# A change to a kernel

A Trainium2 kernel in Tile for eight cores. Each change is traced through the code before it is run; then its result is given, and at the end why.

## The inputs

From the reference program:

~~~python
D_MODEL = 1024
BATCH = 1
SEQ = 256
DEPTH = 4
GRID_W = 64
CTX_LEN = 256
N_MIXERS = 3
N_HEADS = 16
HEAD_DIM = D_MODEL // N_HEADS
WIN_H = 8
WIN_W = 16
CONV_W = 3
POOL_WINDOWS = (2, 4, 8, 16)
N_POOL_GROUPS = len(POOL_WINDOWS)
POOL_GC = D_MODEL // N_POOL_GROUPS
D_FF = ((8 * D_MODEL // 3 + 255) // 256) * 256
N_MOD = 6
EPS = 1e-6
N_LAYERS_A = (DEPTH + 2) // 3
N_LAYERS_B = (DEPTH + 1) // 3
N_LAYERS_C = DEPTH // 3
kernel_name = "hybrid_natten_shortconv_pool_dit"
_drawn_inputs = setup_float32
def setup_float32(seed: int = 0) -> dict:
    key = jax.random.key(0)
    ks = jax.random.split(key, 20)
    D, F = D_MODEL, D_FF
    f32 = jnp.float32
    def nrm(k, shape, s):
        return jax.random.normal(k, shape, f32) * s
    return {
        "x": nrm(ks[0], (BATCH, SEQ, D), 1.0),
        "c": nrm(ks[1], (BATCH, D), 1.0),
        "ctx": nrm(ks[2], (BATCH, CTX_LEN, D), 1.0),
        "c_ctx": nrm(ks[3], (D,), 1.0),
        "adaln_w": nrm(ks[4], (DEPTH, D, N_MOD * D), 0.5 * D ** -0.5),
        "adaln_b": nrm(ks[5], (DEPTH, N_MOD * D), 0.02),
        "norm_mix_g": 1.0 + nrm(ks[6], (DEPTH, D), 0.05),
        "norm_ffn_g": 1.0 + nrm(ks[7], (DEPTH, D), 0.05),
        "ffn_w1": nrm(ks[8], (DEPTH, D, F), D ** -0.5),
        "ffn_w3": nrm(ks[9], (DEPTH, D, F), D ** -0.5),
        "ffn_w2": nrm(ks[10], (DEPTH, F, D), F ** -0.5),
        "na_w_qkv": nrm(ks[11], (N_LAYERS_A, D, 3 * D), D ** -0.5),
        "na_w_o": nrm(ks[12], (N_LAYERS_A, D, D), D ** -0.5),
        "na_rpb": nrm(ks[13], (N_LAYERS_A, N_HEADS, 2 * WIN_H - 1, 2 * WIN_W - 1), 0.2),
        "sc_w_in": nrm(ks[14], (N_LAYERS_B, D, 3 * D), D ** -0.5),
        "sc_conv_w": nrm(ks[15], (N_LAYERS_B, CONV_W, D), CONV_W ** -0.5),
        "sc_w_out": nrm(ks[16], (N_LAYERS_B, D, D), D ** -0.5),
        "pool_w": nrm(ks[17], (N_LAYERS_C, N_POOL_GROUPS, POOL_GC, POOL_GC), POOL_GC ** -0.5),
        "pool_scale": 1.0 + nrm(ks[18], (N_LAYERS_C, D), 0.1),
        "final_g": 1.0 + nrm(ks[19], (D,), 0.05),
    }
def setup_float32(seed=0):
    import zlib
    import numpy as np
    out = dict(_drawn_inputs(seed))
    spreads = {}
    factors = {'na_rpb': 8.0}
    for name, (base, spread) in spreads.items():
        noise = np.random.default_rng([zlib.crc32(name.encode()), seed]).standard_normal(out[name].shape)
        drawn = base * np.exp(spread * noise) if base else spread * noise
        out[name] = __import__('jax').numpy.asarray(drawn.astype(out[name].dtype))
    for name, factor in factors.items():
        out[name] = (out[name] * factor).astype(out[name].dtype)
    return out
def setup_inputs():
    return {k: jnp.asarray(v).astype(jnp.bfloat16) for k, v in setup_float32(0).items()}
~~~

## The kernel

This version passes the check below. Parts that the changes do not touch are left out, as marked.

~~~python
from concourse import mybir
import concourse.bass as bass
BF = mybir.dt.bfloat16
F32 = mybir.dt.float32
AL = mybir.AluOpType
AF = mybir.ActivationFunctionType
AX = mybir.AxisListType
GROUP = [list(range(8))]
S8 = ("core_a", "core_b", "hbm")
EPS = 1e-6
RS2 = (16 / 5) ** 2
T = 256
WINDOW = 4
NB = {"x": 2, "c": 2, "x0": 1, "x1": 1}
# ... lines 15 to 20 left out
def input_shard_spec():
    return {
# ... lines 23 to 34 left out
        "sc_conv_w": (None, None, S8),
        "sc_w_out": (None, None, S8),
        "pool_w": (None, ("core_a", "core_b"), None, "hbm"),
# ... lines 38 to 49 stand in the diff
    def act(self, shape, tag, dtype=F32, bufs=None):
        self.n += 1
        kw = {} if bufs is None else {"bufs": bufs}
        return self.ac.tile(shape, dtype, name=f"{tag}_{self.n}", tag=tag, **kw)
# ... lines 54 to 70 stand in the diff
        cc.wait_inc(r, inc, acquire=[out[:]])
    def gbuf(self, kind, s, t):
        self.n += 1
        w = 128 if kind in ("Go", "Z") else 130 + shifts(t)
        hs, ht = home(s, t)
        tag = "G2" if kind == "Gf" else kind
        return self.ex.tile([128, 8, w], BF, name=f"{kind}{s}_{self.n}", tag=f"{tag}{ht}_{hs}", bufs=2 if tag in ("Gm", "G2") else 1)
    def wdma(self, out, in_):
        i = self.nc.sync.dma_start(out=out, in_=in_)
        if len(self.wq) >= WINDOW:
            self.tc.add_manual_dep(i.ins, self.wq[-WINDOW].ins.name,
                                   mybir.DependencyInfo(mybir.DependencyClass.Sync, mybir.DependencyReason.DATA), reason="window")
        self.wq.append(i)
    def setup(self):
# ... lines 85 to 87 left out
        V = cst.tile([28, 128], BF, name="vecs")
        self.adw = {}
# ... lines 90 to 103 left out
        V2 = cst.tile([9, 128], BF, name="vecs2")
        q.dma_start(out=V2[0:4, :], in_=ins["norm_ffn_g"][:, :])
        q.dma_start(out=V2[4:5, :], in_=ins["final_g"][:].unsqueeze(0))
        q.dma_start(out=V2[5:8, :], in_=ins["sc_conv_w"][0])
        q.dma_start(out=V2[8:9, :], in_=ins["pool_scale"][0:1, :])
        self.V2 = V2
        self.W["qkv0"].update(self.load_cols("wqkv0", ins["na_w_qkv"][0], 2, (0, 2)))
        idf = cst.tile([128, 128], F32, name="idf")
        nc.gpsimd.memset(idf[:], 0.0)
        nc.gpsimd.affine_select(out=idf[:], in_=idf[:], compare_op=AL.not_equal, fill=1.0, base=0,
                                pattern=[[-1, 128]], channel_multiplier=1)
# ... lines 115 to 117 left out
        idb = cst.tile([128, 128], BF, name="idb")
        nc.vector.tensor_copy(idb[:], idf[:])
# ... lines 120 to 123 left out
        self.idf, self.idb, self.ones = idf, idb, ones
        th = cst.tile([128, 2], F32, name="cth")
        nc.scalar.activation(th[:], cT[:], AF.Tanh, scale=0.5)
        hc = cst.tile([128, 2], F32, name="chalf")
        nc.vector.tensor_scalar(hc[:], cT[:], 0.5, None, AL.mult)
        sc = cst.tile([128, 2], BF, name="silu_c")
        nc.vector.scalar_tensor_tensor(sc[:], th[:], 1.0, hc[:], AL.add, AL.mult)
# ... lines 131 to 163 stand in the diff
            d[j] = self.wt.tile([128, 1024], BF, name=f"adw{l}_{j}", tag="adw", bufs=8)
# ... lines 165 to 186 stand in the diff
                g = self.VT if jj == 1 else self.VT2
                nc.vector.tensor_scalar(A[:, jj, :], M[:, jj, :], 1.0, g[:, l:l + 1], AL.add, AL.mult)
        if j0 <= 5 < j1:
# ... lines 190 to 195 stand in the diff
            for h in range(parts):
                n = 8 // parts
                self.wdma(t[j][:, n * h:n * h + n, :], src[128 * n * h:128 * n * (h + 1), bass.ds(self.pid * 128 + j * 1024, 128)].rearrange("(k p) c -> p k c", p=128))
        return t
    def load_o(self, name, src):
        t = self.wt.tile([128, 8, 128], BF, name=name, tag="wo", bufs=2)
        for h in range(4):
            self.wdma(t[:, 2 * h:2 * h + 2, :], src[256 * h:256 * h + 256].rearrange("(k p) c -> p k c", p=128))
        return t
    def load_ffn(self, l):
# ... lines 206 to 209 left out
        for h in range(8):
            for w, nm in ((w1, "ffn_w1"), (w3, "ffn_w3")):
                self.wdma(w[:, h, :], self.ins[nm][l, 128 * h:128 * h + 128])
# ... lines 213 to 217 left out
    def bias_consts(self):
# ... lines 219 to 221 left out
        for half, dr0 in ((0, 5), (1, 4)):
            src = bass.AP(tensor=h[:, :, :, :].tensor, offset=dr0 * 31 - 48, ap=[[1, 64], [465, 4], [1, 219]])
            self.wdma(raw[half * 64:(half + 1) * 64], src)
        self.mask = mask = self.cst.tile([128, 64], BF, name="wmask")
        nc.gpsimd.memset(mask[:], 0.0)
        for half in range(2):
            m = mask[half * 64:(half + 1) * 64]
            nc.gpsimd.affine_select(out=m[:, 0:48], in_=m[:, 0:48], compare_op=AL.is_ge, fill=-1e30,
                                    base=-55, pattern=[[1, 48]], channel_multiplier=1)
            nc.gpsimd.affine_select(out=m[:, 16:64], in_=m[:, 16:64], compare_op=AL.is_ge, fill=-1e30,
                                    base=54, pattern=[[-1, 48]], channel_multiplier=-1)
        flip = self.cst.tile([128, 128], BF, name="flip")
        nc.gpsimd.memset(flip[:], 0.0)
        for half in range(2):
            fs = flip[:, half * 64:(half + 1) * 64]
            nc.gpsimd.affine_select(out=fs, in_=fs, compare_op=AL.not_equal, fill=1.0, base=-63 - 64 * half,
# ... lines 238 to 248 stand in the diff
        nc.gpsimd.iota(self.df[:], pattern=[[-128, 2], [1, T]], base=0, channel_multiplier=-1, allow_small_or_imprecise_dtypes=True)
        self.ed = cst.tile([128, 2, 8], F32, name="pm_e")
        for i, (b, st) in enumerate(((0, 1), (8, -1))):
            nc.gpsimd.iota(self.ed[:, i, :], pattern=[[st, 8]], base=b, channel_multiplier=0, allow_small_or_imprecise_dtypes=True)
    def pool_scalars(self):
        nc, cst = self.nc, self.cst
        vp = nc.vector.partition_id()
        self.grp = vp // 2
        tab = cst.tile([128, 4, 4], F32, name="pm_tab")
        for w in range(4):
            h = float(1 << w)
            for i, v in enumerate((h, 1 - h, 2 * h, 0.5 / h)):
                nc.gpsimd.memset(tab[:, w, i:i + 1], v)
        self.tab = tab
    def pool_matrix(self):
        nc, cst = self.nc, self.cst
        self.pm_h = h = cst.tile([128, 4], F32, name="pm_h")
        nc.vector.tensor_copy(h[:].unsqueeze(1), self.tab[:, bass.ds(self.grp, 1), :])
        self.PM = cst.tile([128, 2, T], BF, name="PM")
        cnt = cst.tile([128, 2, 8], F32, name="pm_c")
        self.pm_i = inv = cst.tile([128, T], F32, name="pm_i")
        nc.vector.tensor_scalar(cnt[:], self.ed[:], h[:, 0:1], h[:, 2:3], AL.add, AL.min)
# ... lines 271 to 287 stand in the diff
            hs, ht = home(s, t)
            P = self.ex.tile([128, 130 + shifts(t)], BF, name=f"P{l}{half}{s}{t}", tag=f"P{ht}_{hs}", bufs=2)
            if shifts(t):
                self.nc.vector.tensor_copy(P[:, 128:130], self.M[l][:, 3 * half, :])
            out.append(P)
        return out
    def norm_a(self, s, t, P, scale):
# ... lines 295 to 311 stand in the diff
        nt = len(G)
        m = self.act([128, nt], "rs_m", bufs=4)
# ... lines 314 to 340 stand in the diff
        ps = self.psum([128, len(G), 130], "mm")
        for t, g in enumerate(G):
# ... lines 343 to 348 stand in the diff
    def shift(self, ps, s, M=128, scale=None):
        c = 128 + si_of(s)
        b = self.act([128, 1], "b", bufs=12)
        if scale is None:
            self.nc.scalar.copy(b[0:M, :], ps[0:M, 0, c:c + 1])
        else:
            self.nc.scalar.activation(b[0:M, :], ps[0:M, 0, c:c + 1], AF.Copy, scale=scale)
        return b
    def qk(self, ps, R, s, nm):
        nc = self.nc
# ... lines 359 to 391 stand in the diff
        out = {}
        tiles = {}
        for t in range(2):
            for h in range(2):
                hs = slice(h * 64, (h + 1) * 64)
                key = (h, t) if nb == 2 else h
                if key not in tiles:
                    tiles[key] = self.psum([128, 2, T], "mm")
                S = tiles[key]
                for j, kv in enumerate(kvs):
                    b = lbias is not None and j == 0
                    slot = S[:, j if nb == 2 else t, :]
                    nc.tensor.matmul(slot, lhsT=q[hs, t * 128:(t + 1) * 128], rhs=kv["k"][hs, :], start=True, stop=not b)
                    if b:
# ... lines 406 to 463 stand in the diff
        self.exch(G, o, "R p f -> S p R f", "repeat", s)
    def out_proj(self, w, gate, s, t):
# ... lines 466 to 472 stand in the diff
        self.nc.vector.scalar_tensor_tensor(xn[:], ps, gate, self.xT[s, t], AL.mult, AL.add)
        self.xT[s, t] = xn[:]
    def ffn(self, l, s, G):
        nc, nb = self.nc, NB[s]
        w1, w3, w2 = self.W[f"f{l}"]
        rows = (128, 128, 96)
        own = s if nb == 2 else "xc"[int(s[1])]
        a = [self.act([128, nb, 128], f"a{i}_{own}", BF, bufs=1) for i in range(3)]
# ... lines 481 to 629 stand in the diff
        for k in kinds:
            for t in range(NB[s]):
                G = self.gbuf(k, s, t)
# ... lines 633 to 663 stand in the diff
                    return
                yield from self.attend(s, l, [d, kv["c"]] if s == "x" else [d], l // 3 if s == "x" else None)
# ... lines 666 to 720 stand in the diff
        self.W["o1"] = self.load_o("wout", self.ins["sc_w_out"][0])
    def load1f(self):
        self.W["f1"] = self.load_ffn(1)
    def load2(self):
        self.load_adaln(2, 0, 6)
        self.W["pw"] = self.cst.tile([128, 2, 128], BF, name="pw")
        self.wdma(self.W["pw"][:], self.ins["pool_w"][0, 0].rearrange("(k p) c -> p k c", p=128))
        self.W["f2"] = self.load_ffn(2)
    def load3(self):
        self.load_adaln(3, 0, 6)
        self.W["qkv3"] = self.load_cols("wqkv1", self.ins["na_w_qkv"][1], 4, (1, 2, 0))
        self.W["o3"] = self.load_o("wo1", self.ins["na_w_o"][1])
        self.W["f3"] = self.load_ffn(3)
    def run(self):
        nc, cst, ins = self.nc, self.cst, self.ins
        self.dst, self.W, self.kv, self.Go, self.Z = {}, {}, {}, {}, {}
        self.M = [cst.tile([128, 6, 2], F32, name=f"M{l}") for l in range(4)]
        self.A = [cst.tile([128, 6, 2], F32, name=f"A{l}") for l in range(4)]
        self.modr = {k: self.ex.tile([128, 8, n * 2], F32, name=f"modr{k[0]}_{k[1]}")
                     for k, n in (((0, 0), 2), ((0, 2), 4), ((1, 0), 6), ((2, 0), 6), ((3, 0), 6))}
        self.chan("m", self.modr.values(), ring=72)
        self.setup()
        self.load_adaln(0, 2, 6)
# ... lines 744 to 763 stand in the diff
            tc.psum_pool(name="ps", bufs=1) as ps:
        E = mybir.EngineType
        with tc.manual_schedule(engines={E.PE, E.Activation, E.DVE, E.Pool}):
            K(tc, ins, outs, (cst, wt, ex, ac, ps)).run()
~~~

## The check

Each version is built for the chip and then run in the instruction-level simulator with its race detector on. The run must end, and the outputs must be finite and agree with the reference within bounds. A version can fail by a data race, a semaphore race, a deadlock, NaN or inf, wrong values, a read of memory that it has not written, or a refusal by the build. The simulator fills memory that was never written with NaN and refuses most reads of bytes that still belong to an earlier tile. Tile gives a tile its slot at its first write; tiles of one tag take their slots in the order in which the code first writes them, while other ready work may be reordered; a deadlock over slots is found when the kernel is built. The race detector takes semaphore waits and drains, with what follows from them, as order. Queue order serves between TensorE's matmuls and transposes, except in the row-tile case below; on another engine it does not order a compute instruction's write after an earlier compute instruction's read, whatever the distance. It also counts as data races, when nothing orders them, two engines on one PSUM bank and 32-partition quadrant, reads included; two matmuls from different row tiles of one tiling mode into one bank and quadrant; and two Pool instructions in which different Q7 cores both read or both write the same 16 partitions, the cores being counted from each operand's start partition. A wait on an engine's compute instruction covers its earlier compute instructions. Most reads of SBUF or PSUM bytes last written under another tensor's name are refused, padding included.

## Change 1, to the kernel above

~~~diff
--- before.py
+++ after.py
@@ -38,12 +38,27 @@
         "pool_scale": (None, S8),
         "final_g": (S8,),
     }
+def chain(a, b):
+    yield from a
+    return (yield from b)
+def both(*gens):
+    out, live = [None] * len(gens), list(enumerate(gens))
+    while live:
+        for i, g in list(live):
+            try:
+                next(g)
+            except StopIteration as e:
+                out[i] = e.value
+                live.remove((i, g))
+                continue
+            yield
+    return out
 class K:
     def __init__(self, tc, ins, outs, pools):
         self.tc, self.nc, self.ins, self.outs = tc, tc.nc, ins, outs
         self.cst, self.wt, self.ex, self.ac, self.ps = pools
         self.n = 0
-        self.pending, self.cc, self.sems, self.wq = {}, {}, {}, []
+        self.cc, self.sems, self.wq, self.open = {}, {}, [], None
     def psum(self, shape, tag, dtype=F32):
         self.n += 1
         return self.ps.tile(shape, dtype, name=f"{tag}_{self.n}", tag=tag, bufs={"mm": 4, "big": 2, "msc": 2}[tag])
@@ -54,17 +69,24 @@
     def raw(self, t):
         return t[:].bitcast(mybir.dt.int32)
     def chan(self, stream, outs, ring=None):
-        self.pending[stream] = (list(outs), ring or len(outs))
+        self.shut(True)
+        outs = list(outs)
+        block = self.tc.collective(replica_groups=GROUP, shared_outs=[t[:] for t in outs], sems=ring or len(outs), stream=stream)
+        cc = block.__enter__()
+        self.open = stream, block, cc, outs
+        self.cc[stream] = cc
+        self.sems[stream] = list(cc.sems)[-len(outs):]
+    def shut(self, wait):
+        if self.open:
+            _, block, cc, outs = self.open
+            if wait:
+                cc.wait_entry_barrier(synchronizes=[t[:] for t in outs])
+            block.__exit__(None, None, None)
+            self.open = None
     def exch(self, out, src, pattern, kind, stream):
-        pend = self.pending.pop(stream, None)
-        if pend is None:
-            self.send(self.cc[stream], out, src, pattern, kind, stream)
-            return
-        outs, n = pend
-        with self.tc.collective(replica_groups=GROUP, shared_outs=[t[:] for t in outs], sems=n, stream=stream) as cc:
-            self.cc[stream] = cc
-            self.sems[stream] = list(cc.sems)[-len(outs):]
-            self.send(cc, out, src, pattern, kind, stream)
+        self.send(self.cc[stream], out, src, pattern, kind, stream)
+        if self.open and self.open[0] == stream:
+            self.shut(False)
     def send(self, cc, out, src, pattern, kind, stream):
         r = self.sems[stream].pop(0)
         inc = cc.remote_dma_broadcast_einops(self.raw(out), self.raw(src), remote_sem=r, **{kind: pattern})
@@ -131,33 +153,34 @@
         self.sc = sc
         self.pool_consts()
         self.pool_scalars()
-        self.adaln(0, self.adw[0], 0, 2)
         self.xT = {}
-        self.VT = self.vectors(V, 28)
-        self.residual_in("c")
+        self.V = V
     def residual_in(self, s):
         nc = self.nc
         pt = self.psum([128, 2, 128], "msc", BF)
         for t in range(2):
             nc.tensor.transpose(pt[:, t, :], self.xl[s][:, t, :], self.idb[:])
+        yield
         for t in range(2):
             xt = self.act([128, 128], f"xT{t}_{s}", bufs=3)
             nc.vector.tensor_copy(xt[:], pt[:, t, :])
             self.xT[s, t] = xt[:]
-    def xin(self):
-        self.residual_in("x")
+            yield
     def vectors(self, V, n):
         nc, cst = self.nc, self.cst
         vps = self.psum([128, n], "msc", BF)
         nc.tensor.transpose(vps[:], V[:, :], self.idb[0:n, 0:n])
+        yield
         VT = cst.tile([128, n], F32, name=f"VT{n}")
         nc.vector.tensor_copy(VT[:], vps[:])
         return VT
     def vec2(self):
-        self.VT2 = self.vectors(self.V2, 9)
+        self.VT2 = yield from self.vectors(self.V2, 9)
+        yield
         self.taps = self.cst.tile([128, 3, 128], BF, name="taps")
         for i in range(3):
             self.nc.vector.tensor_scalar(self.taps[:, i, :], self.idb[:], self.VT2[:, 5 + i:6 + i], None, AL.mult)
+        yield
     def load_adaln(self, l, a, b):
         d = self.adw.setdefault(l, {})
         for j in range(a, b):
@@ -165,22 +188,29 @@
             for h in range(1 if l == 0 else 2):
                 n = 1024 if l == 0 else 512
                 self.wdma(d[j][:, h * n:(h + 1) * n], self.ins["adaln_w"][l, :, j * 1024 + h * n:j * 1024 + (h + 1) * n])
-    def adaln(self, l, adw, j0, j1):
-        nc, n = self.nc, (j1 - j0) * 2
+    def adaln(self, l, j0, j1):
+        nc, n, adw = self.nc, (j1 - j0) * 2, self.adw[l]
         ps = self.psum([128, 8, n], "msc")
         for c in range(8):
             for j in range(j0, j1):
                 nc.tensor.matmul(ps[:, c, (j - j0) * 2:(j - j0) * 2 + 2], lhsT=adw[j][:, c * 128:(c + 1) * 128],
                                  rhs=self.sc[:], start=True, stop=True)
+        yield
         snd = self.ex.tile([128, 8, n], F32, name=f"mods{l}_{j0}")
         nc.vector.tensor_copy(snd[:], ps[:])
         rcv = self.modr[(l, j0)]
         self.exch(rcv, snd, "R p S f -> S p R f", "rearrange", "m")
+        yield
+        if (l, j0) == (0, 0):
+            self.VT = yield from self.vectors(self.V, 28)
+            yield
     def adaln_recv(self, l, j0, j1):
         nc, rcv, M = self.nc, self.modr[(l, j0)], self.M[l]
         nc.vector.tensor_reduce(M[:, j0:j1, :].rearrange("p j s -> p (j s)"), rcv[:].rearrange("p r n -> p n r"), axis=AX.X, op=AL.add)
+        yield
         for s in range(2):
             nc.vector.tensor_tensor(M[:, j0:j1, s], M[:, j0:j1, s], self.VT[:, 4 + l * 6 + j0:4 + l * 6 + j1], AL.add)
+        yield
         A = self.A[l]
         for jj in (1, 4):
             if j0 <= jj < j1:
@@ -190,6 +220,19 @@
             nc.vector.tensor_scalar(A[:, 5, :], M[:, 5, :], 0.5, None, AL.mult)
         if l == 2 and j0 <= 2 < j1:
             nc.vector.tensor_scalar(A[:, 2, :], M[:, 2, :], self.VT2[:, 8:9], None, AL.mult)
+        yield
+    def adalns(self):
+        yield from self.adaln(0, 0, 2)
+        yield from self.adaln_recv(0, 0, 2)
+        yield "first"
+        yield from self.vec2()
+        yield from self.adaln(0, 2, 6)
+        yield from self.adaln_recv(0, 2, 6)
+        yield "r0"
+        for l in (1, 2, 3):
+            yield from self.adaln(l, 0, 6)
+            yield from self.adaln_recv(l, 0, 6)
+            yield f"r{l}"
     def load_cols(self, name, src, parts, js=(0, 1, 2)):
         t = {j: self.wt.tile([128, 8, 128], BF, name=f"{name}{j}", tag=f"w3x{j}", bufs=2) for j in js}
         for j in js:
@@ -238,11 +281,14 @@
                                     pattern=[[1, 64]], channel_multiplier=1)
         self.flip = flip
         self.B = self.cst.tile([128, 4, 6, 64], BF, name="rpbT")
-    def bias(self, lhs):
-        for lh in lhs:
+    def biases(self):
+        for lh in range(4):
             r = self.raw_b[:, lh, :]
             win = bass.AP(tensor=r.tensor, offset=r.offset, ap=[list(r.ap[0]), [31, 6], [1, 64]])
             self.nc.vector.tensor_tensor(self.B[:, lh], win, self.mask[:].unsqueeze(1).to_broadcast([128, 6, 64]), AL.add)
+            yield
+            if lh == 1:
+                yield from self.pool_matrix()
     def pool_consts(self):
         nc, cst = self.nc, self.cst
         self.df = cst.tile([128, 2, T], F32, name="pm_d")
@@ -271,17 +317,21 @@
         nc.vector.tensor_copy(inv[:, 8:T - 8], h[:, 3:4].to_broadcast([128, T - 16]))
         nc.vector.reciprocal(inv[:, 0:8], cnt[:, 0, :])
         nc.vector.reciprocal(inv[:, T - 8:T], cnt[:, 1, :])
+        yield
+        for t in range(2):
+            yield from self.pool_rows(t)
     def pool_rows(self, t):
         nc, h, inv = self.nc, self.pm_h, self.pm_i
         a = self.act([128, T], "pm_a", bufs=1)
         b = self.act([128, T], "pm_b", bufs=1)
         nc.vector.scalar_tensor_tensor(a[:], self.df[:, t, :], h[:, 0:1], inv[:], AL.is_le, AL.mult)
+        yield
         nc.vector.scalar_tensor_tensor(b[:], self.df[:, t, :], h[:, 1:2], a[:], AL.is_ge, AL.mult)
+        yield
         d, e = t * 128, (1 - t) * 128
         nc.vector.tensor_tensor(self.PM[:, t, d:d + 128], b[:, d:d + 128], self.idf[:], AL.subtract)
         nc.vector.tensor_copy(self.PM[:, t, e:e + 128], b[:, e:e + 128])
-    def pm1(self): self.pool_rows(0)
-    def pm2(self): self.pool_rows(1)
+        yield
     def norm_prep(self, l, half, s):
         out = []
         for t in range(NB[s]):
@@ -295,17 +345,21 @@
         nc, xT = self.nc, self.xT[s, t]
         sq = self.act([128, 128], "xsq", BF, bufs=4)
         nc.scalar.activation(sq[:], xT, AF.Square)
+        yield
         if scale is not None:
             nc.vector.tensor_scalar(P[:, 0:128], xT, scale, None, AL.mult)
+            yield
         return sq
     def norm_send(self, kind, s, t, P, sq):
         nc = self.nc
         pss = self.psum([128, 1], "msc")
         nc.tensor.matmul(pss[:], lhsT=sq[:], rhs=self.ones[:], start=True, stop=True)
+        yield
         c = 128 + shifts(t)
         nc.vector.tensor_scalar(P[:, c:c + 2].bitcast(F32), pss[:], RS2 / 1024, RS2 * EPS / 8, AL.mult, AL.add)
         G = self.dst[s, kind].pop(0)
         self.exch(G, P, "R p f -> S p R f", "repeat", s)
+        yield
         return G
     def rs_col(self, G):
         nc, I32 = self.nc, mybir.dt.int32
@@ -314,27 +368,36 @@
         for t, g in enumerate(G):
             c = 128 + shifts(t)
             nc.vector.tensor_reduce(m[:, t:t + 1], g[:, :, c:c + 2].bitcast(F32).rearrange("p r t -> p t r"), axis=AX.X, op=AL.add)
+            yield
         yi = self.act([128, nt], "rs_y", I32, bufs=4)
         nc.vector.tensor_scalar(yi[:], m[:].bitcast(I32), -0.5, float(0x5F3759DF), AL.mult, AL.add)
+        yield
         y = yi[:].bitcast(F32)
         q = self.act([128, nt], "rs_q", bufs=4)
         nc.vector.tensor_tensor(q[:], y, y, AL.mult)
+        yield
         v = self.act([128, nt], "rs_v", bufs=4)
         nc.vector.scalar_tensor_tensor(v[:], q[:], -1.0, m[:], AL.mult, AL.mult)
+        yield
         p = self.act([128, nt], "rs_p", bufs=4)
         nc.vector.scalar_tensor_tensor(p[:], v[:], 4.2, v[:], AL.add, AL.mult)
+        yield
         p2 = self.act([128, nt], "rs_p2", bufs=4)
         nc.vector.scalar_tensor_tensor(p2[:], p[:], 7.0, v[:], AL.add, AL.mult)
+        yield
         rs = self.act([128, nt], "rs", bufs=6)
         nc.vector.scalar_tensor_tensor(rs[:], p2[:], 7.0, y, AL.add, AL.mult)
+        yield
         return rs
     def rs_row(self, rs):
         nc, nt = self.nc, rs.shape[1]
         rp = self.psum([128, nt, 128], "msc")
         for t in range(nt):
             nc.tensor.matmul(rp[:, t, :], lhsT=rs[:, t:t + 1].to_broadcast([128, 128]), rhs=self.idf[:], start=True, stop=True)
+        yield
         R = self.act([128, nt, 128], "R", bufs=4)
         nc.scalar.copy(R[:], rp[:])
+        yield
         return R
     def proj(self, G, w_of, M=128):
         nc = self.nc
@@ -343,6 +406,7 @@
             n = 128 + shifts(t)
             for k in range(8):
                 nc.tensor.matmul(ps[0:M, t, 0:n], lhsT=w_of(k), rhs=g[:, k, 0:n], start=(k == 0), stop=(k == 7))
+            yield
         return ps
     def tok(self, ps, M=128):
         return ps[0:M, :, 0:128]
@@ -359,33 +423,34 @@
         f = 0.125 if nm == "q" else 1.0
         t = self.act([128, 2, 128], "qk_t", bufs=3)
         nc.vector.tensor_tensor(t[:], self.tok(ps), R[:], AL.mult)
+        yield
         b = self.shift(ps, s, scale=f)
         o = self.act([128, T], f"{nm}_{s}", BF, bufs=1)
         nc.scalar.activation(o[:], t[:].rearrange("p a b -> p (a b)"), AF.Identity, bias=b[:], scale=f)
+        yield
         return o
     def qkv(self, l, s, G, d):
         nc, c, w = self.nc, 128 + si_of(s), self.W[f"qkv{l}"]
-        ps = {"k": self.proj(G, lambda k: w[1][:, k, :])}
-        rs = self.rs_col(G)
-        yield "Q0"
+        ps = {"k": (yield from self.proj(G, lambda k: w[1][:, k, :]))}
+        rs = yield from self.rs_col(G)
         if "q" in d:
-            ps["q"] = self.proj(G, lambda k: w[0][:, k, :])
-        R = self.rs_row(rs)
+            ps["q"] = yield from self.proj(G, lambda k: w[0][:, k, :])
+        R = yield from self.rs_row(rs)
         for nm in ps:
-            d[nm] = self.qk(ps[nm], R, s, nm)
-        yield "Q1"
+            d[nm] = yield from self.qk(ps[nm], R, s, nm)
         pv = self.psum([128, 3, 128], "mm")
         for t in (2, 0, 1):
             for k in range(8):
                 lhs = G[t][:, k, 0:128] if t < 2 else G[0][:, k, c:c + 1].to_broadcast([128, 128])
                 nc.tensor.matmul(pv[:, t, :], lhsT=lhs, rhs=w[2][:, k, :], start=(k == 0), stop=(k == 7))
+            yield
         vb = self.act([128, 128], "vb", bufs=2)
         nc.scalar.copy(vb[:], pv[:, 2, :])
-        v = self.act([128, 2, 128], f"v_{s}", BF, bufs=1)
+        yield
+        d["v"] = v = self.act([128, 2, 128], f"v_{s}", BF, bufs=1)
         for t in range(2):
             nc.vector.scalar_tensor_tensor(v[:, t, :], pv[:, t, :], rs[:, t:t + 1], vb[:], AL.mult, AL.add)
-        d["v"] = v
-        yield "Q2"
+            yield
     def scores(self, q, kvs, lbias):
         nc = self.nc
         nb = len(kvs)
@@ -406,58 +471,52 @@
                         d0 = 2 - 2 * t
                         nc.tensor.matmul(slot, lhsT=self.flip[:], rhs=self.B[:, lbias * 2 + h, d0:d0 + 4, :].rearrange("p a b -> p (a b)"), start=False, stop=True)
                 out[h, t] = S[:] if nb == 2 else S[:, t, :]
+                yield
         return out
-    def softmax(self, tiles, W):
-        nc = self.nc
-        out, prev = [], None
-        def finish(p):
-            P, sm = p
-            r = self.act([128, 1], "rcp", bufs=4)
-            nc.vector.reciprocal(r[:], sm[:])
-            Pn = self.act([128, W], "Pn", BF, bufs=4)
-            nc.vector.tensor_scalar(Pn[:], P[:], r[:], None, AL.mult)
-            out.append(Pn)
-        for S in tiles:
-            if W == 512:
-                S = S.rearrange("p a b -> p (a b)")
-            nm = self.act([128, 1], "nmax", bufs=4)
-            nc.vector.tensor_reduce(nm[:], S, axis=AX.X, op=AL.max, negate=True)
-            P = self.act([128, W], "P", BF, bufs=3)
-            sm = self.act([128, 1], "psumr", bufs=4)
-            nc.scalar.activation(P[:], S, AF.Exp, bias=nm[:], accum_out=sm[:])
-            if prev:
-                finish(prev)
-            prev = (P, sm)
-        finish(prev)
-        return out
+    def softmax(self, S, W):
+        nc = self.nc
+        if W == 512:
+            S = S.rearrange("p a b -> p (a b)")
+        nm = self.act([128, 1], "nmax", bufs=4)
+        nc.vector.tensor_reduce(nm[:], S, axis=AX.X, op=AL.max, negate=True)
+        yield
+        P = self.act([128, W], "P", BF, bufs=4)
+        sm = self.act([128, 1], "psumr", bufs=4)
+        nc.scalar.activation(P[:], S, AF.Exp, bias=nm[:], accum_out=sm[:])
+        yield
+        r = self.act([128, 1], "rcp", bufs=4)
+        nc.vector.reciprocal(r[:], sm[:])
+        yield
+        Pn = self.act([128, W], "Pn", BF, bufs=4)
+        nc.vector.tensor_scalar(Pn[:], P[:], r[:], None, AL.mult)
+        yield
+        return Pn
     def attend(self, s, l, kvs, lbias):
         nc = self.nc
         nk = 2 * len(kvs)
-        S = self.scores(kvs[0]["q"], kvs, lbias)
-        yield "A0"
-        Pn = []
-        for t in range(2):
-            Pn.append(self.softmax([S[0, t], S[1, t]], nk * 128))
-            yield f"A{t + 1}"
+        S = yield from self.scores(kvs[0]["q"], kvs, lbias)
         self.Go[s] = []
         for t in range(2):
+            Pn = yield from both(*(self.softmax(S[h, t], nk * 128) for h in range(2)))
             PT = []
             for h in range(2):
                 tp = self.psum([128, nk, 128], "big", BF)
                 for k in range(nk):
-                    nc.tensor.transpose(tp[:, k, :], Pn[t][h][:, k * 128:(k + 1) * 128], self.idb[:])
+                    nc.tensor.transpose(tp[:, k, :], Pn[h][:, k * 128:(k + 1) * 128], self.idb[:])
+                yield
                 PT.append(self.act([128, nk, 128], f"PT{h}", BF, bufs=2))
                 (nc.scalar.copy if t == 0 or h == 0 else nc.vector.tensor_copy)(PT[h][:], tp[:])
-            yield f"A{2 * t + 3}"
+                yield
             po = self.psum([128, 128], "msc")
             for h in range(2):
                 hs = slice(h * 64, (h + 1) * 64)
                 for k in range(nk):
                     nc.tensor.matmul(po[hs, :], lhsT=kvs[k // 2]["v"][:, k % 2, hs], rhs=PT[h][:, k, :], start=(k == 0), stop=(k == nk - 1))
+            yield
             o = self.ex.tile([128, 128], BF, name=f"o{l}_{s}{t}", tag=f"o{t}_{s}", bufs=2)
             nc.vector.tensor_copy(o[:], po[:])
             self.o_send(o, s, t)
-            yield f"A{2 * t + 4}"
+            yield
     def o_send(self, o, s, t):
         G = self.dst[s, f"Go{t}"].pop(0)
         self.Go[s].append(G)
@@ -466,7 +525,9 @@
         ps = self.psum([128, 128], "msc")
         for k in range(8):
             self.nc.tensor.matmul(ps[:], lhsT=w[:, k, :], rhs=self.Go[s][t][:, k, :], start=(k == 0), stop=(k == 7))
+        yield
         self.residual(ps[:], gate, s, t)
+        yield
     def residual(self, ps, gate, s, t):
         hs, ht = home(s, t)
         xn = self.act([128, 128], f"xT{ht}_{hs}", bufs=3)
@@ -481,149 +542,169 @@
         wide = [128, nb, 128]
         def gate_a(i, p1, p3):
             m = rows[i]
-            t1 = self.act(wide, "t1", bufs=2)
+            t1 = self.act(wide, f"t1_{own}", bufs=2)
             nc.vector.tensor_tensor(t1[0:m], self.tok(p1, m), R[0:m], AL.mult)
-            t3 = self.act(wide, "t3", bufs=2)
+            yield
+            t3 = self.act(wide, f"t3_{own}", bufs=2)
             nc.vector.tensor_tensor(t3[0:m], self.tok(p3, m), R[0:m], AL.mult)
+            yield
             b1, hb = self.shift(p1, s, m), self.shift(p1, s, m, 0.5)
-            h1 = self.act(wide, "h1", BF, bufs=2)
+            h1 = self.act(wide, f"h1_{own}", BF, bufs=2)
             nc.scalar.activation(h1[0:m], t1[0:m], AF.Identity, bias=b1[0:m])
-            th = self.act(wide, "th", bufs=3)
+            yield
+            th = self.act(wide, f"th_{own}", bufs=2)
             nc.scalar.activation(th[0:m], t1[0:m], AF.Tanh, bias=hb[0:m], scale=0.5)
+            yield
             b3 = self.shift(p3, s, m)
-            h3 = self.act(wide, "h3", BF, bufs=2)
+            h3 = self.act(wide, f"h3_{own}", BF, bufs=2)
             nc.scalar.activation(h3[0:m], t3[0:m], AF.Identity, bias=b3[0:m])
+            yield
             return h1, h3, th
         def gate_b(i, h1, h3, th):
             m = rows[i]
-            g = self.act(wide, "g", BF, bufs=2)
+            g = self.act(wide, f"g_{own}", BF, bufs=2)
             nc.vector.tensor_tensor(g[0:m], h1[0:m], h3[0:m], AL.mult)
+            yield
             nc.vector.scalar_tensor_tensor(a[i][0:m], th[0:m], 1.0, g[0:m], AL.add, AL.mult)
+            yield
         def half(i, j):
             m, w = rows[i], (w1, w3)[j]
             return self.proj(G, lambda k: w[:, k, i * 128:i * 128 + m], m)
-        p = half(0, 0)
-        rs = self.rs_col(G)
-        yield "F0"
-        p = p, half(0, 1)
-        R = self.rs_row(rs)
-        ga = gate_a(0, *p)
-        yield "F1"
-        p = half(1, 0)
-        yield "F2"
-        gb = gate_a(1, p, half(1, 1))
-        gate_b(0, *ga)
-        yield "F3"
-        p = half(2, 0)
-        yield "F4"
-        q = half(2, 1)
-        gate_b(1, *gb)
-        yield "F5"
-        ga = gate_a(2, p, q)
-        yield "F6"
+        p = yield from half(0, 0)
+        rs = yield from self.rs_col(G)
+        q = yield from half(0, 1)
+        R = yield from self.rs_row(rs)
+        R = R[:]
+        ga = yield from gate_a(0, p, q)
+        p = yield from half(1, 0)
+        q = yield from half(1, 1)
+        gb = yield from gate_a(1, p, q)
+        yield from gate_b(0, *ga)
+        p = yield from half(2, 0)
+        q = yield from half(2, 1)
+        yield from gate_b(1, *gb)
+        ga = yield from gate_a(2, p, q)
         banks = [[self.psum([128, 4, 128], tag) for tag in ("big", "mm")] for _ in range(nb)]
-        def down(t, kts):
-            for mt in range(8):
-                b, o = divmod(mt, 4)
+        def down(t, b, kts):
+            for o in range(4):
+                mt = b * 4 + o
                 for kt in kts:
                     m = rows[kt]
                     nc.tensor.matmul(banks[t][b][:, o, :], lhsT=w2[0:m, kt, mt * 128:(mt + 1) * 128], rhs=a[kt][0:m, t, :],
                                      start=(kt == 0 and o == 0), stop=(kt == 2 and o == 3))
         for t in range(nb):
-            down(t, (0, 1))
-        gate_b(2, *ga)
-        yield "G"
+            for b in range(2):
+                down(t, b, (0, 1))
+                yield
+        yield from gate_b(2, *ga)
         self.Z[s] = []
         for t in range(nb):
             hs, ht = home(s, t)
-            down(t, (2,))
             Y = self.ex.tile([128, 8, 128], BF, name=f"Y{l}{s}{t}", tag=f"Y{ht}_{hs}", bufs=1)
-            nc.scalar.copy(Y[:, 0:4, :], banks[t][0][:])
-            nc.vector.tensor_copy(Y[:, 4:8, :], banks[t][1][:])
+            for b in range(2):
+                down(t, b, (2,))
+                yield
+                (nc.scalar.copy, nc.vector.tensor_copy)[b](Y[:, 4 * b:4 * b + 4, :], banks[t][b][:])
+                if b == 0:
+                    yield
             Z = self.dst[s, f"Z{t}"].pop(0)
             self.exch(Z, Y, "R p S f -> S p R f", "rearrange", s)
             self.Z[s].append(Z)
-            yield f"H{t}"
+            yield
     def ffn_sum(self, l, s, t):
         nc, si = self.nc, si_of(s)
         ps = self.psum([128, 128], "msc")
         for k in range(8):
             nc.tensor.matmul(ps[:], lhsT=self.idb[:], rhs=self.Z[s][t][:, k, :], start=(k == 0), stop=(k == 7))
+        yield
         self.residual(ps[:], self.A[l][:, 5, si:si + 1], s, t)
+        yield
     def conv(self, G, s, win):
         nc = self.nc
-        pc = self.proj(G, lambda k: win[1][:, k, :])
-        rs = self.rs_col(G)
-        yield "Q0"
-        pv = self.proj(G, lambda k: win[2][:, k, :])
-        R = self.rs_row(rs)
+        pc = yield from self.proj(G, lambda k: win[1][:, k, :])
+        rs = yield from self.rs_col(G)
+        pv = yield from self.proj(G, lambda k: win[2][:, k, :])
+        R = yield from self.rs_row(rs)
         wide = [128, 2, 128]
-        tcv = self.act(wide, "t1", bufs=2)
+        tcv = self.act(wide, f"t1_{s}", bufs=2)
         nc.vector.tensor_tensor(tcv[:], self.tok(pc), R[:], AL.mult)
-        tv = self.act(wide, "t3", bufs=2)
+        yield
+        tv = self.act(wide, f"t3_{s}", bufs=2)
         nc.vector.tensor_tensor(tv[:], self.tok(pv), R[:], AL.mult)
+        yield
         bc, bv = self.shift(pc, s), self.shift(pv, s)
-        gc = self.act(wide, "gc", BF, bufs=2)
+        gc = self.act(wide, f"h1_{s}", BF, bufs=2)
         nc.scalar.activation(gc[:], tcv[:], AF.Identity, bias=bc[:])
+        yield
         cv = self.act([128, T + 2], "cv", BF, bufs=2)
         nc.vector.memset(cv[:, 0:1], 0.0)
         nc.vector.memset(cv[:, T + 1:T + 2], 0.0)
         flat = "p a b -> p (a b)"
         nc.vector.scalar_tensor_tensor(cv[:, 1:T + 1], tv[:].rearrange(flat), bv[:], gc[:].rearrange(flat), AL.add, AL.mult)
-        yield "Q1"
-        pb = self.proj(G, lambda k: win[0][:, k, :])
-        tb = self.act(wide, "th", bufs=3)
+        yield
+        pb = yield from self.proj(G, lambda k: win[0][:, k, :])
+        tb = self.act(wide, f"th_{s}", bufs=2)
         nc.vector.tensor_tensor(tb[:], self.tok(pb), R[:], AL.mult)
+        yield
         bb = self.shift(pb, s)
-        yield "Q2"
+        yield
         pt = self.psum([128, T], "msc")
         for i in range(3):
             nc.tensor.matmul(pt[:], lhsT=self.taps[:, i, :], rhs=cv[:, i:i + T], start=(i == 0), stop=(i == 2))
+        yield
         self.Go[s] = []
         for t in range(2):
             o = self.ex.tile([128, 128], BF, name=f"oc_{s}{t}", tag=f"o{t}_{s}", bufs=2)
             nc.vector.scalar_tensor_tensor(o[:], tb[:, t, :], bb[:], pt[:, t * 128:(t + 1) * 128], AL.add, AL.mult)
             self.o_send(o, s, t)
-        yield "Q3"
+            yield
     def poolmix(self, G, s):
         nc, si = self.nc, si_of(s)
-        us = self.act([128, 2, T], "usel", BF, bufs=2)
-        for t in range(2):
-            nc.vector.tensor_copy(us[:, :, t * 128:(t + 1) * 128], G[t][:, bass.ds(self.grp * 2, 2), 0:128])
-        rs = self.rs_col(G)
-        z = self.act([128, 2, 128], "z", BF, bufs=2)
+        us = []
+        for t in range(2):
+            us.append(self.act([128, 2, 128], f"usel{t}", BF, bufs=2))
+            nc.vector.tensor_copy(us[t][:], G[t][:, bass.ds(self.grp * 2, 2), 0:128])
+            yield
+        rs = yield from self.rs_col(G)
         pz = self.psum([128, 2, 128], "msc")
         for t in range(2):
             for k in range(2):
-                nc.tensor.matmul(pz[:, t, :], lhsT=us[:, k, t * 128:(t + 1) * 128], rhs=self.W["pw"][:, k, :], start=(k == 0), stop=(k == 1))
-        yield "P0"
-        for t in range(2):
-            nc.scalar.activation(z[:, t, :], pz[:, t, :], AF.Copy, scale=rs[:, t:t + 1])
+                nc.tensor.matmul(pz[:, t, :], lhsT=us[t][:, k, :], rhs=self.W["pw"][:, k, :], start=(k == 0), stop=(k == 1))
+            yield
+        z = []
+        for t in range(2):
+            z.append(self.act([128, 128], f"z{t}", BF, bufs=2))
+            nc.scalar.activation(z[t][:], pz[:, t, :], AF.Copy, scale=rs[:, t:t + 1])
+            yield
         ps = self.psum([128, T], "msc")
         for t in range(2):
-            nc.tensor.matmul(ps[:], lhsT=z[:, t, :], rhs=self.PM[:, t, :], start=(t == 0), stop=(t == 1))
+            nc.tensor.matmul(ps[:], lhsT=z[t][:], rhs=self.PM[:, t, :], start=(t == 0), stop=(t == 1))
+        yield
         return ps
     def final(self, s, t):
         nc = self.nc
         hs, ht = home(s, t)
         P = self.ex.tile([128, 132], BF, name=f"Pf{s}", tag=f"P{ht}_{hs}", bufs=2)
         nc.vector.memset(P[:, 128:130], 0.0)
-        self.ffn_sum(3, s, t)
-        sq = self.norm_a(s, t, P, None)
+        yield
+        yield from self.ffn_sum(3, s, t)
+        sq = yield from self.norm_a(s, t, P, None)
         u = self.act([128, 128], "uf", BF, bufs=2)
         nc.vector.tensor_scalar(u[:], self.xT[s, t], self.VT2[:, 4:5], None, AL.mult)
-        yield "S"
+        yield
         pt = self.psum([128, 128], "big", BF)
         nc.tensor.transpose(pt[:], u[:], self.idb[:])
+        yield
         nc.vector.tensor_copy(P[:, 0:128], pt[:])
-        G = self.norm_send("Gf0", s, t, P, sq)
-        yield "N"
-        rs = self.rs_col([G])
-        O = self.act([128, 8, 128], "O", BF, bufs=2)
+        yield
+        G = yield from self.norm_send("Gf0", s, t, P, sq)
+        rs = yield from self.rs_col([G])
+        O = self.ex.tile([128, 8, 128], BF, name=f"O{t}{s}", tag=f"Y{ht}_c", bufs=1)
         nc.vector.tensor_scalar(O[:, 0:6], G[:, 0:6, 0:128], rs[:], None, AL.mult)
+        yield
         nc.scalar.activation(O[:, 6:8], G[:, 6:8, 0:128], AF.Copy, scale=rs[:])
         nc.sync.dma_start(out=self.outs[0][0, ht * 128:(ht + 1) * 128, :], in_=O[:].rearrange("p r f -> p (r f)"))
-        yield "E"
+        yield
     def phase(self, i, s):
         kinds = (("Gm",), ("Go", "G2", "Z", "Gm"), ("Go", "G2", "Z", "Gm", "G2"), ("Z", "Gm"), ("Go",), ("G2", "Z", "Gf"))[i]
         outs = []
@@ -633,31 +714,30 @@
                 self.dst.setdefault((s, f"{k}{t}"), []).append(G)
                 outs.append(G)
         self.chan(s, outs)
-    def norm(self, kind, s, P, scale, before, names):
-        sq = []
+        yield
+    def norm(self, kind, s, P, scale, before):
+        G = []
+        sq = yield from both(*(chain(before(t), self.norm_a(s, t, P[t], scale)) for t in range(NB[s])))
         for t in range(NB[s]):
-            before(t)
-            sq.append(self.norm_a(s, t, P[t], scale))
-            yield f"{names[0]}{t}"
-        G = []
-        for t in range(NB[s]):
-            G.append(self.norm_send(f"{kind}{t}", s, t, P[t], sq[t]))
-            yield f"{names[1]}{t}"
+            G.append((yield from self.norm_send(f"{kind}{t}", s, t, P[t], sq[t])))
         return G
     def stream(self, s):
         si = si_of(s)
-        self.phase(0, s)
+        yield from self.phase(0, s)
+        yield from self.residual_in(s)
         for l in range(4):
             last = l == 3
             M, A = self.M[l], self.A[l]
+            yield f"L{l}"
             P = self.norm_prep(l, 0, s)
-            before = (lambda t: self.ffn_sum(l - 1, s, t)) if l else (lambda t: None)
-            G = yield from self.norm("Gm", s, P, A[:, 1, si:si + 1], before, "SN")
+            yield
+            before = (lambda t: self.ffn_sum(l - 1, s, t)) if l else (lambda t: iter(()))
+            G = yield from self.norm("Gm", s, P, A[:, 1, si:si + 1], before)
             if l in (0, 3):
                 kv = self.kv.setdefault(l, {})
                 d = kv.setdefault(s, {})
                 if not (last and s == "c"):
-                    self.phase(4 if last else 1, s)
+                    yield from self.phase(4 if last else 1, s)
                     d["q"] = None
                 yield from self.qkv(l, s, G, d)
                 if last and s == "c":
@@ -666,55 +746,54 @@
                 if last:
                     return
             elif l == 1:
-                self.phase(2, s)
+                yield from self.phase(2, s)
                 yield from self.conv(G, s, self.W["win"])
+            yield f"O{l}"
             P = self.norm_prep(l, 1, s)
+            yield
             if l == 2:
                 ps = yield from self.poolmix(G, s)
-                before = lambda t: self.residual(ps[:, t * 128:(t + 1) * 128], A[:, 2, si:si + 1], s, t)
+                def before(t):
+                    self.residual(ps[:, t * 128:(t + 1) * 128], A[:, 2, si:si + 1], s, t)
+                    yield
             else:
                 before = lambda t: self.out_proj(self.W[f"o{l}"], M[:, 2, si:si + 1], s, t)
-            G = yield from self.norm("G2", s, P, A[:, 4, si:si + 1], before, "OM")
+            G = yield from self.norm("G2", s, P, A[:, 4, si:si + 1], before)
             if l == 2:
-                self.phase(3, s)
+                yield from self.phase(3, s)
             yield from self.ffn(l, s, G)
     def block(self, t):
         s = f"x{t}"
         M, A = self.M[3], self.A[3]
+        yield from self.phase(5, s)
+        P = self.norm_prep(3, 1, s)
+        yield
         self.xT[s, 0] = self.xT["x", t]
         self.Go[s] = [self.Go["x"][t]]
-        self.phase(5, s)
-        P = self.norm_prep(3, 1, s)
-        G = yield from self.norm("G2", s, P, A[:, 4, 0:1], lambda _: self.out_proj(self.W["o3"], M[:, 2, 0:1], s, 0), "OM")
+        G = yield from self.norm("G2", s, P, A[:, 4, 0:1], lambda _: self.out_proj(self.W["o3"], M[:, 2, 0:1], s, 0))
         yield from self.ffn(3, s, G)
         yield from self.final(s, 0)
+    def loads(self):
+        self.load1()
+        yield
+        self.load1f()
+        yield
+        self.load2()
+        yield
+        self.load3()
+        yield
     def warm(self, n):
         ps = self.psum([128, 512], "msc")
         for _ in range(n):
             self.nc.tensor.matmul(ps[:], lhsT=self.idb[:], rhs=self.hotw[:], start=True, stop=True)
     def ordered(self, text):
         for tok in text.split():
-            st, name = tok.split(".")
-            if st == "w":
-                self.warm(int(name))
+            name, n = tok[:-len(tok.lstrip("abclwxyz"))], int(tok.lstrip("abclwxyz"))
+            if name == "w":
+                self.warm(n)
                 continue
-            if st == "m" and name:
-                getattr(self, name)()
-                continue
-            for n in name.split(","):
-                got = next(self.gen[st])
-                assert got == n, (tok, n, got)
-    def a0r(self): self.adaln_recv(0, 0, 2)
-    def a0b(self): self.adaln(0, self.adw[0], 2, 6)
-    def a0br(self): self.adaln_recv(0, 2, 6)
-    def a1(self): self.adaln(1, self.adw[1], 0, 6)
-    def a1r(self): self.adaln_recv(1, 0, 6)
-    def a2(self): self.adaln(2, self.adw[2], 0, 6)
-    def a2r(self): self.adaln_recv(2, 0, 6)
-    def a3(self): self.adaln(3, self.adw[3], 0, 6)
-    def a3r(self): self.adaln_recv(3, 0, 6)
-    def b0(self): self.bias((0, 1))
-    def b1(self): self.bias((2, 3))
+            for _ in range(n):
+                next(self.gen[name])
     def load1(self):
         self.load_adaln(1, 0, 6)
         self.W["win"] = self.load_cols("win", self.ins["sc_w_in"][0], 4, (1, 2, 0))
@@ -744,20 +823,13 @@
         self.bias_consts()
         self.W["o0"] = self.load_o("wo0", ins["na_w_o"][0])
         self.W["f0"] = self.load_ffn(0)
-        self.gen = {"c": self.stream("c"), "x": self.stream("x"), "x0": self.block(0), "x1": self.block(1)}
+        self.gen = {"c": self.stream("c"), "x": self.stream("x"), "y": self.block(0), "z": self.block(1),
+                    "a": self.adalns(), "b": self.biases(), "l": self.loads()}
         self.ordered("""
-            w.3 m.a0r c.S0,S1 w.1 c.N0,N1 m.xin x.S0,S1 m.load1 w.3 x.N0,N1 w.3
-            c.Q0,Q1,Q2 c.A0,A1 x.Q0 c.A2 x.Q1 c.A3 m.b0 x.Q2 c.A4,A5,A6 m.vec2 m.a0b x.A0,A1 m.a0br c.O0,O1 x.A2 c.M0,M1 x.A3,A4,A5,A6
-            c.F0,F1 x.O0,O1 c.F2 x.M0,M1 c.F3,F4 m.a1 c.F5,F6,G m.pool_matrix c.H0,H1 m.load1f
-            x.F0,F1 m.a1r x.F2 c.S0,S1 x.F3 c.N0,N1 x.F4,F5,F6 m.pm1 c.Q0,Q1,Q2 x.G m.pm2 c.Q3 x.H0,H1
-            m.load2 w.2 c.O0,O1 w.2 x.S0 c.M0,M1 x.S1 w.3 x.N0,N1
-            c.F0,F1 x.Q0 c.F2 x.Q1 c.F3 x.Q2 c.F4 x.Q3 c.F5,F6 m.a2 c.G x.O0,O1 c.H0 x.M0,M1 c.H1 m.b1
-            x.F0,F1 m.a2r x.F2,F3 m.load3 c.S0,S1 x.F4 c.N0,N1 x.F5,F6,G c.P0 x.H0,H1 c.O0,O1 m.a3 c.M0,M1 w.2 x.S0,S1 c.F0 x.N0,N1
-            c.F1,F2,F3 x.P0 m.a3r c.F4 x.O0,O1 c.F5 x.M0,M1 c.F6,G,H0,H1
-            x.F0,F1,F2,F3 c.S0,S1 x.F4 c.N0,N1 x.F5,F6,G c.Q0,Q1 x.H0,H1 c.Q2 w.3 x.S0,S1 w.3 x.N0,N1 w.6
-            x.Q0,Q1,Q2 x.A0,A1 w.3 x.A2 w.3 x.A3 w.2 x.A4 w.2 x.A5,A6 x0.O0 w.2 x0.M0 x1.O0 w.2 x1.M0 w.3
-            x0.F0,F1,F2,F3 x1.F0,F1 x0.F4,F5,F6 x1.F2,F3 x0.G,H0 x1.F4,F5,F6 x0.S x1.G x0.N x1.H0 x0.E w.4 x1.S,N,E
+            a8 b11 c72 x72 a9 l1 a6 l1 c69 x69 l1 a6 c40 x40 c69 x69 l1 a6 c14 x14 c83 x83 c33 x70 y68 z68
         """)
+        for g in self.gen.values():
+            assert next(g, 0) == 0
 def kernel(tc, ins, outs):
     with tc.sbuf_pool(name="cst", bufs=1) as cst, tc.sbuf_pool(name="wt", bufs=1) as wt, \
             tc.sbuf_pool(name="ex", bufs=1) as ex, tc.sbuf_pool(name="ac", bufs=2) as ac, \
~~~

### Trace

1. Hunks in order.
 - `chain` and `both` are generator helpers; `pending` is dropped and `open` added.
 - `chan` enters the collective at once and `shut` leaves it. `exch` sends, then shuts the block of its own stream.
 - `setup` loses adaln, `vectors` and `residual_in("c")`. `residual_in`, `vectors`, `vec2`, `adaln`, `adaln_recv`, `biases`, `pool_matrix` and `pool_rows` become generators.
 - Norm, rs, proj, qk and qkv gain yields. `softmax` takes one tile, `P` goes to bufs=4, and two softmaxes interleave through `both`.
 - Tags `t1,t3,h1,th,h3,g` gain `_{own}`; `th` goes from bufs 3 to 2; `gc` becomes `h1_{s}`. `usel` and `z` are split per t.
 - `down` works bank by bank, and `O` moves to `ex` under `Y{ht}_c`.
 - `ordered` takes counts, and an exhaustion assert follows.

2. Do the counts match the yields? A surplus raises StopIteration, and a deficit fails `assert next(g, 0) == 0`. For `a`: adaln(0,0,2) gives 2, `vectors` 1, and the yield after it 1, so 4; adaln_recv gives 3, "first" 1: 8. Next, vec2 3, adaln 2, recv 3, "r0" 1: 9. Each later layer is 2+3+1=6. `a8 a9 a6 a6 a6` matches. For `b`: 4, plus pool_matrix 1+2·3=7, is 11. For `l`: four.

3. Stream `c`, layer 0. phase 1, residual_in 3, "L0" 1, yield 1, norm `both` 2·2=4 and sends 4: 14; phase(1) makes 15. qkv: proj 2, rs_col 2+6=8, proj 2, rs_row 2, two qk 4, pv 3, vb 1, v 2: 24, giving 39. attend: scores 4, each t 8+4+1+1=14, so 32, giving 71; "O0" makes 72.

4. Next leg: yield 1, norm 2·(2+2)+4=12, so 13. ffn with nb=2: 2+8+2+2+5, then 2+2+5+2, then 2+2+2+5, then down 4, gate_b 2, tail 4+4: 55. With the label that is 69. Layer 1: 13, phase 1, conv 2+8+2+2+4+2+1+1+1+2=25, label 1: 40. Layer 2: 13+1=14, then 1+poolmix 15+norm 10+phase 1+ffn 55+label 1=83. Layer 3 for c: 13+20=33, and for x 13+1+24+32=70. All match.

5. Blocks y and z: phase 1, yield 1, norm 6, so 8. ffn with nb=1: 1+7+1+2+5, then 1+1+5+2, then 1+1+2+5, then 2+2+4=42, giving 50. final: 1+2+1+1+1+1+2+7+1+1=18. That is 68. Each generator is parked on its last yield, so the final `next` returns 0. The parse `tok[:-len(tok.lstrip("abclwxyz"))]` on "a8" gives "a" and 8.

6. Is any value read before its producer is traced? `c72` needs `A[0][:,1]` and `M[0][:,0]`, made by recv(0,0,2) inside a8. `VT` is assigned at the end of adaln(0,0,2), before recv reads it. `VT2` comes from vec2 before recv(0,2,6) uses it for jj=4. Halting at "O0" keeps `M[0][:,2]` and `A[0][:,4]` reads behind a9. Layer 1 starts after the first a6, layer 2 after the second, layer 3 after the third. `B` and `PM` come from b11. x's layer 0 attention reads `kv["c"]`, finished in c72. `adw[0]` existed when the removed call read it in setup, and `load1` precedes adaln(1).

7. Can the early collective nest or hang? `chan("m")` opens before setup, and the first exch, in a8, closes it. phase(0,c) is closed by its Gm send, phase(1) by the first Go, phase(2) by conv's first Go, phase(3) by the first Z, phase(4) by Go, phase(5) by G2. With `c72` run whole before `x72`, no other `chan` or m-exchange falls between opening and closing. `shut(True)` therefore never finds an open block, and the bare exit after send has the same form as the removed `with`. The body of `tc.collective` is not printed.

8. Do shared outputs get slots at entry without waiting on later readers? Go and Z have one slot. At phase(2) the layer 0 Go was read by out_proj and Z by the ffn_sum of the norm just done. Gm uses slots A, B, A, B for phases 0 to 3; at phase(2) conv has yet to read B, but the new Gm takes A. G2 takes A, then B and A at phase(2), layer 0's ffn being fully traced. At phase(3), Z was read by layer 2's norm. phase(5) takes G2 in B and Gf in A, whose layer 2 ffn reads are done. Semaphores: every list is emptied before the next phase of that stream.

9. PSUM slots: 4+2+2=8 banks. scores for x holds four `mm` tiles; k, q and pv are already read. In ffn, `mm` pairs are consumed by gate_a before the next pair, and banks use 2 `big` and 2 `mm`. In `both`, two out_proj hold two `msc`, then both residuals read before `pss`. poolmix's `ps` is read in norm before any further `msc`. No cycle appears.

10. Accumulation in `down`: per bank, o=0 kt=0 has start, and later o find their columns' bits clear and overwrite, as the Trainium skill's PSUM page describes for one `first_mm` per bank. The kt=2 pass adds without start. Bank b=0 is copied by ScalarE while PE writes b=1, another bank. In scores, h=0 and h=1 row tiles go to separate tiles.

11. Buffer depth: th0 and th1 are both live until `gate_b(0)`; two slots hold them, and gate_a(2) comes after `gate_b(1)`. `b` has 12 and `Pn` 4. x0 maps to own "x" and x1 to "c", used only after those streams. `R[:]` is an AP, so `R[0:m]` stays legal. Split usel is fully written over [128,2,128], and z over [128,128].

12. `O` is [128,8,128] BF, Y's shape, and columns 0:6 and 6:8 are both written before the DMA. The last c-stream Y was sent in layer 2, and Tile holds the slot until that send's read. Names O0x0 and O0x1 differ. `home` is not printed.

13. Weight slots: load1's adw is traced after adaln(0), load2's after adaln(1), load3's after adaln(2). load3's third w3x and wo tiles follow layer 0's readers. Depths in load_ffn are left out, but f0's readers precede load2 and f1's precede load3.

14. Space: the gate tags go from 11 KiB (gc included) to 2·9=18, `P` adds 1 and `O` in `ac` frees 4, so growth is 4 KiB. The total cannot be formed, load_ffn and part of setup being left out; this stays as remaining risk.

15. Weighing: counts, producers, slots and banks all close, and no fault was met. The riskiest new access is the collective entry at `phase` time, which claims receive buffers earlier; it is closed by `if self.open and self.open[0] == stream: self.shut(False)` with the serial order string. The forecast is a pass, with the unseen SBUF total and the collective block as what remains.

Verdict before the run: it passes the check (chance of passing: 82 in 100).

### Result

The version passed the check.

## Why change 1 passed

A near version read memory that it had not written, or went out of bounds:

~~~text
concourse.bass_interp.WorkerFailure: Worker process crashed during simulation: 1 (exit code 1), 2 (exit code 1), 3 (exit code 1), 4 (exit code 1), 5 (exit code 1), 6 (exit code 1), 7 (exit code 1), 8 (exit code 1)
Worker 1 raised RuntimeError: Attempt to read data for sbuf tensor M0_111 (id: 6) accessed memory that's uninitialized
(The other workers' errors are in this exception's `raised`, and on stderr.)
~~~

From that version to this one:

~~~diff
--- before.py
+++ after.py
@@ -729,6 +729,7 @@
             last = l == 3
             M, A = self.M[l], self.A[l]
+            yield f"L{l}"
             P = self.norm_prep(l, 0, s)
-            yield f"L{l}"
+            yield
             before = (lambda t: self.ffn_sum(l - 1, s, t)) if l else (lambda t: iter(()))
             G = yield from self.norm("Gm", s, P, A[:, 1, si:si + 1], before)
@@ -748,6 +749,7 @@
                 yield from self.phase(2, s)
                 yield from self.conv(G, s, self.W["win"])
+            yield f"O{l}"
             P = self.norm_prep(l, 1, s)
-            yield f"O{l}"
+            yield
             if l == 2:
                 ps = yield from self.poolmix(G, s)
@@ -825,5 +827,5 @@
                     "a": self.adalns(), "b": self.biases(), "l": self.loads()}
         self.ordered("""
-            a8 b11 c71 x71 a9 l1 a6 l1 c68 x68 l1 a6 c39 x39 c68 x68 l1 a6 c13 x13 c82 x82 c32 x69 y68 z68
+            a8 b11 c72 x72 a9 l1 a6 l1 c69 x69 l1 a6 c40 x40 c69 x69 l1 a6 c14 x14 c83 x83 c33 x70 y68 z68
         """)
         for g in self.gen.values():
~~~

The easiest place to break is the copy in `norm_prep`, `self.nc.vector.tensor_copy(P[:, 128:130], self.M[l][:, 3 * half, :])`. For layer 0 and `half` = 1 it reads column 3 of `self.M[0]`, which only `adaln_recv(0, 2, 6)` writes, and that call is traced in `a9`. The order string runs `c72 x72` before `a9`.

``yield f"O{l}"`` now stands before `P = self.norm_prep(l, 1, s)`. The 72nd step of `c` stops at "O0", so the copy is traced only in `c69`, after `a9`.

In the near version the call stood above that yield. Its 71 steps are 13 through the norm, 1 for `phase(1)`, 24 for `qkv`, 32 for `attend` and 1 for "O0". The last step therefore traced the copy inside `c71`, ahead of `a9`. The run reports an uninitialized read of `M0_111`. The message does not print the instruction, but in the printed code only the two `norm_prep` copies read `self.M[0]` in `c71` and `x71`, and `norm_prep(0, 0, s)` reads column 0, written in `a8`. That leaves this copy.

The deciding rule comes from the code and the message: a read traced before its first write gets no dependency on that write, and the simulator refuses most such reads, this one included. Layers 1 to 3 were safe either way, as each `a6` precedes them.

On a chip. No chip run of this version is shown, and a pass in the simulator leaves that open.

The trace in hindsight. The forecast was right. Step 6 decided it: it sees that halting at "O0" keeps the later modulation reads behind `a9`. It names `M[0][:,2]` and `A[0][:,4]` but not the earliest such read, column 3 in `norm_prep`, which the near version broke.

The counts recompute: 8, 9 and 6 for `a`, 11 for `b`, 72, 69, 40, 14, 83, 33 and 70 for the streams, 68 for each block, and 4 KiB of growth.

Code that is not printed carried parts of step 7 (the collective's body), step 12 (`home`), step 13 (`load_ffn`) and step 14 (the SBUF total). The pass settles that the space fits and that opening the collectives at `phase` time neither deadlocks nor races in the simulator.

To carry over. When a kernel's trace order is cut at generator yields, list every read between a yield and the next, helper calls such as `norm_prep` included, and check that the step that writes those columns comes earlier in the order string.
